# A change to a kernel

A Trainium2 kernel in Tile for eight cores. Each change is traced through the code before it is run; then its result is given, and at the end why.

## The reference

~~~python
import jax, jax.numpy as jnp
from jax import lax
import numpy as np
D_MODEL = 2048
BATCH = 1
SEQ = 256
DEPTH = 1
D_MIX = D_MODEL
CONV_W = D_MIX // 2
CONV_GROUPS = 16
GLA_HEADS = 4
GLA_DV = D_MIX - CONV_W
HEAD_V = GLA_DV // GLA_HEADS
GLA_DK = GLA_DV // 2
HEAD_K = GLA_DK // GLA_HEADS
GATE_RANK = 16
GATE_TAU = 16
CHUNK = 64
CONV_K = 3
D_FF = 5632
EPS = 1e-6
D_IN = 3 * CONV_W + 2 * GLA_DK + 2 * GLA_DV + GATE_RANK
kernel_name = "hybrid_conv_gla_convffn_adaln"
def rmsnorm(x, w):
    x32 = x.astype(jnp.float32)
    y = x32 * lax.rsqrt(jnp.mean(x32 * x32, axis=-1, keepdims=True) + EPS)
    return (y * w.astype(jnp.float32)).astype(x.dtype)
def causal_dwconv3(u, w):
    s = u.shape[1]
    up = jnp.pad(u, ((0, 0), (CONV_K - 1, 0), (0, 0)))
    return up[:, :s] * w[0] + up[:, 1:s + 1] * w[1] + up[:, 2:] * w[2]
def gla_chunked(q, k, v, log_a):
    bsz, s, h, dk = q.shape
    dv = v.shape[-1]
    nc = s // CHUNK
    def to_chunks(t):
        return t.reshape(bsz, nc, CHUNK, h, t.shape[-1]).transpose(1, 0, 3, 2, 4).astype(jnp.float32)
    mask = jnp.tril(jnp.ones((CHUNK, CHUNK), dtype=bool))[None, None, :, :, None]
    def step(state, inp):
        qc, kc, vc, gc = inp
        b = jnp.cumsum(gc, axis=2)
        diff = b[:, :, :, None, :] - b[:, :, None, :, :]
        decay = jnp.exp(jnp.where(mask, diff, -jnp.inf))
        scores = jnp.einsum('bhid,bhjd,bhijd->bhij', qc, kc, decay)
        o = jnp.einsum('bhij,bhje->bhie', scores, vc) + jnp.einsum('bhid,bhde->bhie', qc * jnp.exp(b), state)
        b_last = b[:, :, -1:, :]
        state = jnp.exp(b_last[:, :, 0, :])[..., None] * state + jnp.einsum(
            'bhjd,bhje->bhde', kc * jnp.exp(b_last - b), vc)
        return state, o
    state0 = jnp.zeros((bsz, h, dk, dv), jnp.float32)
    _, o = lax.scan(step, state0, (to_chunks(q), to_chunks(k), to_chunks(v), to_chunks(log_a)))
    return o.transpose(1, 0, 3, 2, 4).reshape(bsz, s, h, dv)
def hybrid_mixer(h, w_in, conv_w, gate_w2, gate_b, gla_norm_w, w_out):
    bsz, s, _ = h.shape
    proj = h @ w_in
    splits = np.cumsum([CONV_W, CONV_W, CONV_W, GLA_DK, GLA_DK, GLA_DV, GLA_DV])
    cb, cc, cx, q, k, v, r, a_lr = jnp.split(proj, splits, axis=-1)
    y_conv = cb * causal_dwconv3(cc * cx, conv_w)
    log_a = jax.nn.log_sigmoid((a_lr @ gate_w2 + gate_b).astype(jnp.float32)) / GATE_TAU
    q = q.reshape(bsz, s, GLA_HEADS, HEAD_K) * (HEAD_K ** -0.5)
    k = k.reshape(bsz, s, GLA_HEADS, HEAD_K)
    v = v.reshape(bsz, s, GLA_HEADS, HEAD_V)
    log_a = log_a.reshape(bsz, s, GLA_HEADS, HEAD_K)
    o = gla_chunked(q, k, v, log_a).astype(h.dtype)
    o = rmsnorm(o, gla_norm_w) * jax.nn.silu(r.reshape(bsz, s, GLA_HEADS, HEAD_V))
    y_gla = o.reshape(bsz, s, GLA_DV)
    return jnp.concatenate([y_conv, y_gla], axis=-1) @ w_out
def conv_ffn(h, w_up, ffn_conv_w, w_down):
    u = causal_dwconv3(h @ w_up, ffn_conv_w)
    g, val = jnp.split(u, 2, axis=-1)
    return (jax.nn.silu(g) * val) @ w_down
def setup_float32(seed: int = 0) -> dict:
    key = jax.random.key(0)
    ks = jax.random.split(key, 20)
    n = jax.random.normal
    f = jnp.float32
    L = DEPTH
    return {
        "x": n(ks[0], (BATCH, SEQ, D_MODEL), f),
        "c": n(ks[1], (BATCH, D_MODEL), f),
        "w_mod": n(ks[2], (L, D_MODEL, 6 * D_MODEL), f) * (0.5 * D_MODEL ** -0.5),
        "b_mod": 0.01 * n(ks[3], (L, 6 * D_MODEL), f),
        "mix_pre_w": 1.0 + 0.05 * n(ks[4], (L, D_MODEL), f),
        "mix_post_w": 1.0 + 0.05 * n(ks[5], (L, D_MODEL), f),
        "w_in": n(ks[6], (L, D_MODEL, D_IN), f) * D_MODEL ** -0.5,
        "conv_w": n(ks[7], (L, CONV_K, CONV_W), f) * CONV_K ** -0.5,
        "gate_w2": n(ks[8], (L, GATE_RANK, GLA_DK), f) * GATE_RANK ** -0.5,
        "gate_b": 0.01 * n(ks[9], (L, GLA_DK), f),
        "gla_norm_w": 1.0 + 0.05 * n(ks[10], (L, HEAD_V), f),
        "w_out": n(ks[11], (L, D_MIX, D_MODEL), f) * D_MIX ** -0.5,
        "ffn_pre_w": 1.0 + 0.05 * n(ks[12], (L, D_MODEL), f),
        "ffn_post_w": 1.0 + 0.05 * n(ks[13], (L, D_MODEL), f),
        "w_up": n(ks[14], (L, D_MODEL, 2 * D_FF), f) * D_MODEL ** -0.5,
        "ffn_conv_w": n(ks[15], (L, CONV_K, 2 * D_FF), f) * CONV_K ** -0.5,
        "w_down": n(ks[16], (L, D_FF, D_MODEL), f) * D_FF ** -0.5,
    }
def reference_float32(x, c, w_mod, b_mod, mix_pre_w, mix_post_w, w_in, conv_w, gate_w2, gate_b, gla_norm_w,
              w_out, ffn_pre_w, ffn_post_w, w_up, ffn_conv_w, w_down):
    c_act = jax.nn.silu(c)
    for l in range(DEPTH):
        mod = (c_act @ w_mod[l] + b_mod[l])[:, None, :]
        sh_m, sc_m, g_m, sh_f, sc_f, g_f = jnp.split(mod, 6, axis=-1)
        h = rmsnorm(x, mix_pre_w[l]) * (1 + sc_m) + sh_m
        y = hybrid_mixer(h, w_in[l], conv_w[l], gate_w2[l], gate_b[l], gla_norm_w[l], w_out[l])
        x = x + g_m * rmsnorm(y, mix_post_w[l])
        h = rmsnorm(x, ffn_pre_w[l]) * (1 + sc_f) + sh_f
        y = conv_ffn(h, w_up[l], ffn_conv_w[l], w_down[l])
        x = x + g_f * rmsnorm(y, ffn_post_w[l])
    return x
_drawn_inputs = setup_float32
def setup_float32(seed=0):
    import zlib
    import numpy as np
    out = dict(_drawn_inputs(seed))
    spreads = {}
    factors = {'b_mod': 3.431,
     'mix_post_w': 3.486,
     'gate_b': 8.0,
     'gla_norm_w': 7.809,
     'ffn_pre_w': 2.985,
     'ffn_post_w': 3.92}
    for name, (base, spread) in spreads.items():
        noise = np.random.default_rng([zlib.crc32(name.encode()), seed]).standard_normal(out[name].shape)
        drawn = base * np.exp(spread * noise) if base else spread * noise
        out[name] = __import__('jax').numpy.asarray(drawn.astype(out[name].dtype))
    for name, factor in factors.items():
        out[name] = (out[name] * factor).astype(out[name].dtype)
    return out
def setup_inputs():
    return {k: jnp.asarray(v).astype(jnp.bfloat16) for k, v in setup_float32(0).items()}
def reference(**inputs):
    out = reference_float32(**{k: v.astype(jnp.float32) for k, v in inputs.items()})
    return jax.tree.map(lambda v: v.astype(jnp.bfloat16), out)
~~~

## The kernel

This version passes the check below. Parts that the changes do not touch are left out, as marked.

~~~python
import numpy as np
import ml_dtypes
import concourse.bass as bass
import concourse.tile as tile
from concourse import mybir
BF = mybir.dt.bfloat16
F32 = mybir.dt.float32
ALU = mybir.AluOpType
ACTF = mybir.ActivationFunctionType
EPS = 1e-6
D = 2048
DFF = 5632
GROUPS = [list(range(8))]
QK_SCALE = 128.0 ** -0.5
def input_shard_spec():
    return {
        "w_out": (None, ("core_a", "core_b", "hbm"), None),
        "w_down": (None, ("core_a", "core_b", "hbm"), None),
    }
def _level_masks():
    j = np.arange(128)[:, None]
    i = np.arange(128)[None, :]
    m = np.zeros((128, 8, 128), np.float32)
    for l in range(7):
        b = 1 << l
        m[:, l + 1, :] = (i // (2 * b) == j // (2 * b)) & ((i // b) % 2 == 1) & ((j // b) % 2 == 0)
    m[:, 0, :] = i == j
    return (m * QK_SCALE).astype(ml_dtypes.bfloat16)
def kernel(tc, ins, outs):
    nc = tc.nc
    out = outs[0]
    V, S, P, G = nc.vector, nc.scalar, nc.tensor, nc.gpsimd
    ET = mybir.EngineType
    ident_d = nc.inline_tensor(np.eye(128, dtype=ml_dtypes.bfloat16), "ident")
# ... lines 35 to 44 left out
    with ExitStack() as es:
        wp = es.enter_context(tc.tile_pool(name="wp", bufs=1))
        t8 = es.enter_context(tc.tile_pool(name="t8", bufs=3))
        cp = es.enter_context(tc.tile_pool(name="cp", bufs=1))
        mp = es.enter_context(tc.tile_pool(name="mp", bufs=2))
        rp = es.enter_context(tc.tile_pool(name="rp", bufs=1))
        ps = es.enter_context(tc.tile_pool(name="ps", bufs=4, space=bass.MemoryType.PSUM))
        mA_rx = rp.tile([128, 8, 4], F32, name="mA_rx")
        mB_rx = rp.tile([128, 8, 2], F32, name="mB_rx")
        mS_rx = rp.tile([128, 8, 2], F32, name="mS_rx")
        mH_rx = rp.tile([128, 8, 2], F32, name="mH_rx")
        mC_rx = rp.tile([128, 8, 2], F32, name="mC_rx")
        y_rx = [rp.tile([128, 8, 256], BF, name=f"y_rx{i}") for i in range(2)]
        h_rx = rp.tile([128, 16, 256], BF, name="h_rx")
        f_rx = [t[:].rearrange("p a b -> p (a b)") for t in y_rx]
# ... lines 60 to 64 left out
        def send(dst, src, **kw):
            sm = next(sems)
            inc = cc.remote_dma_broadcast_einops(dst, src, remote_sem=sm, **kw)
            cc.wait_inc(sm, inc, acquire=[dst])
        def allgather(dst, src):
            send(dst, src, repeat="R p f -> S p R f")
        chain = []
        DEPTH = 3
        SYNC = mybir.DependencyInfo(mybir.DependencyClass.Sync, mybir.DependencyReason.DATA)
        todo = []
        held = []
        def load(dst, src):
            todo.append((dst, src))
        def hold(inst):
            held.append(inst)
        def issue(n=1000):
            for dst, src in todo[:n]:
                i = nc.sync.dma_start(out=dst, in_=src)
                if len(chain) >= DEPTH:
                    tc.add_manual_dep(i.ins, chain[-DEPTH].ins.name, SYNC, reason="pace")
                while held:
                    tc.add_manual_dep(i.ins, held.pop().ins.name, SYNC, reason="send first")
                chain.append(i)
            del todo[:n]
        def small(dst, src):
            return nc.sync.dma_start(out=dst, in_=src)
        epsc = cp.tile([128, 1], F32, name="epsc")
        G.memset(epsc[:], EPS)
        def rsqrt(dst, src, scale=1.0):
            S.activation(dst, src, ACTF.Ln, bias=epsc[0:dst.shape[0], :], scale=scale)
            S.activation(dst, dst, ACTF.Exp, scale=-0.5)
        def bank(tag="b", bufs=None):
            return ps.tile([128, 512], F32, tag=tag, name=tag, **({"bufs": bufs} if bufs else {}))
        def joint():
            S.preload_act_table_set("natural_log_exp_and_others")
        def silu_set():
            S.preload_act_table(ACTF.Silu)
        ident = cp.tile([128, 128], BF, name="ident")
        identf = cp.tile([128, 128], F32, name="identf")
        masks = cp.tile([128, 8, 128], BF, name="masks")
        selt = cp.tile([128, 240], BF, name="selt")
        blkt = cp.tile([128, 128], F32, name="blkt")
        isgla = cp.tile([128, 1], mybir.dt.int32, name="isgla")
        crow = cp.tile([128, 16], BF, name="crow")
        cact = cp.tile([128, 16], BF, name="cact")
        browA = cp.tile([1, 512], BF, name="browA")
        browB = cp.tile([1, 4, 256], BF, name="browB")
        one1 = cp.tile([1, 1], BF, name="one1")
        onesD = cp.tile([128, 128], BF, name="onesD")
        onesH = cp.tile([128, 128], BF, name="onesH")
        vr1 = cp.tile([16, 128], BF, name="vr1")
        vrows = cp.tile([96, 128], BF, name="vrows")
        vecs = cp.tile([128, 96], F32, name="vecs")
        prew = cp.tile([128, 16], F32, name="prew")
        gw = cp.tile([32, 128], BF, name="gw")
        xown = cp.tile([32, 2048], BF, name="xown")
        alr = cp.tile([32, 256], BF, name="alr")
        act = cp.tile([128, 6, 256], BF, name="act")
        wA = wp.tile([128, 16, 512], BF, tag="mAC", name="wA")
        wB = wp.tile([128, 16, 768], BF, tag="mBwd", name="wB")
        win = wp.tile([128, 12544], BF, tag="winwg", name="win")
        wa = win[:, 0:256].rearrange("p (k f) -> p k f", f=16)
        wq = win[:, 256:2304].rearrange("p (k f) -> p k f", f=128)
        wk = win[:, 2304:4352].rearrange("p (k f) -> p k f", f=128)
        w1 = win[:, 4352:8448].rearrange("p (k f) -> p k f", f=256)
        w2 = win[:, 8448:12544].rearrange("p (k f) -> p k f", f=256)
        wout = wp.tile([128, 2, 2048], BF, name="wout")
        x_sb = t8.tile([128, 2, 2048], BF, tag="t8", name="x_sb")
        S_sb = cp.tile([128, 8, 2, 128], BF, name="S_sb")
        V.memset(S_sb[:, 0:2, :, :], 0.0)
        wsrc = S_sb[:, 0:2, :, :].rearrange("p a b c -> p (a b c)")
        def warm(n):
            bd = ps.tile([128, 512], F32, tag="tr", name="warm", bufs=2)
            for _ in range(n):
                P.matmul(bd[:], wsrc[:, 0:128], wsrc, start=True, stop=True)
# ... lines 140 to 144 left out
        S.dma_start(out=crow[:], in_=ins["c"][0].rearrange("(p k) -> p k", k=16))
        S.dma_start(out=ident[:], in_=ident_d[:, :])
# ... lines 147 to 177 left out
        S.dma_start(out=vr1[:], in_=rows("mix_pre_w"))
# ... lines 179 to 186 left out
            def gsmall(dst, src):
                G.dma_start(out=dst, in_=src)
# ... lines 189 to 203 left out
        xn = t8.tile([128, 2, 2048], BF, tag="t8", name="xn")
        sq = t8.tile([128, 2, 2048], BF, tag="t8", name="sq")
        ssx = cp.tile([128, 2], F32, name="ssx")
        rsx = cp.tile([128, 2], F32, name="rsx")
        ssp = cp.tile([128, 2, 2], F32, name="ssp")
        XC = 1152
# ... lines 210 to 217 left out
        xnT = t8.tile([128, 16, 256], BF, tag="t8", name="xnT")
        def mod_cols(w, c0, brow, ncol, krange, acc):
            for k in krange:
                if k == 0:
                    for j in range(ncol):
                        P.matmul(acc[:, j:j + 1], brow(j), one1[:], start=(j == 0), stop=False, skip_group_check=True)
                for j in range(ncol):
                    P.matmul(acc[:, j:j + 1], w[:, k, c0 + j * 128:c0 + (j + 1) * 128], cact[:, k:k + 1],
                             start=False, stop=(k == 15), skip_group_check=True)
        def mod_res(acc, ncol, nm):
            res = cp.tile([128, ncol], F32, name=nm)
            i = (S.copy if nm in ("mB", "mS", "mH") else V.tensor_copy)(res[:], acc[:, 0:ncol])
            return res, i
        warm(20)
        bv1 = ps.tile([128, 16], BF, tag="s", name="trv1", bufs=2)
        P.transpose(bv1[:, 0:16], vr1[:], ident[0:16, 0:16])
        S.copy(prew[:], bv1[:, 0:16])
        accA = bank()
        bA = lambda j: browA[0:1, j * 128:(j + 1) * 128]
        for h in range(2):
            for q in range(4):
                b = ps.tile([128, 4, 128], BF, tag=("tr", "s")[q // 2], name="tr", bufs=2)
                for t in range(4):
                    dt_ = 4 * q + t
                    P.transpose(b[:, t, :], xn[:, h, dt_ * 128:(dt_ + 1) * 128], ident[:])
                dst = xnT[:, 4 * q:4 * q + 4, h * 128:(h + 1) * 128]
                if h == 0 and q % 2 == 1:
                    S.copy(dst, b[:])
                else:
                    V.tensor_copy(dst, b[:])
            if h == 0:
                silu_set()
                S.activation(cact[:], crow[:], ACTF.Silu)
                joint()
        mod_cols(wA, 0, bA, 4, range(0, 16), accA)
        mA, mA_copy = mod_res(accA, 4, "mA")
        allgather(mA_rx[:], mA[:])
        hold(mA_copy)
        smalls()
        def late_vectors():
            bv = ps.tile([128, 96], BF, tag="tr", name="trv", bufs=2)
            P.transpose(bv[:, 0:96], vrows[:], ident[0:96, 0:96])
            V.tensor_copy(vecs[:], bv[:, 0:96])
        xT = cp.tile([128, 2, 2, 8, 16], F32, name="xT")
        def own_x():
            V.tensor_copy(identf[:], ident[:])
            bx = bank()
            for j in range(2):
                for c in range(8):
                    t, pos = 2 * c + j, 8 * j + c
                    P.matmul(bx[:, pos * 32:(pos + 1) * 32], xown[:, t * 128:(t + 1) * 128], ident[0:32, 0:32],
                             start=True, stop=True)
            S.copy(xT[:].rearrange("p h a b c -> p (a b) h c"), bx[:].rearrange("p (q h c) -> p q h c", h=2, c=16))
        warm(8)
        preA = cp.tile([128, 16], F32, name="preA")
        V.scalar_tensor_tensor(preA[:], mA_rx[:, 4:8, :].rearrange("p a b -> p (a b)"), 1.0, prew[:],
                               ALU.add, ALU.mult)
        shm = mA_rx[:, 0:4, :].rearrange("p a b -> p (a b)")
        hT = t8.tile([128, 16, 256], BF, tag="t8", name="hT")
        for t in range(16):
            if t % 3 == 2:
                S.activation(hT[:, t, :], xnT[:, t, :], ACTF.Identity, bias=shm[:, t:t + 1], scale=preA[:, t:t + 1])
            else:
                V.tensor_scalar(hT[:, t, :], xnT[:, t, :], preA[:, t:t + 1], shm[:, t:t + 1], ALU.mult, ALU.add)
        def proj(dst, w, c0, m):
            for k in range(16):
                P.matmul(dst, w[:, k, c0:c0 + m], hT[:, k, :], start=(k == 0), stop=(k == 15))
                yield
        def run(g, n=1000):
            for _ in range(n):
                if next(g, 0) == 0:
                    return
        def seq(*gs):
            for g in gs:
                for _ in g:
                    yield 1
        ba = bank()
        bq = bank()
        qg = proj(bq[:, 0:256], wq, 0, 128)
        for k in range(16):
            for h in range(2):
                P.matmul(ba[:, h * 16:(h + 1) * 16], hT[:, k, h * 128:(h + 1) * 128], wa[:, k, :],
                         start=(k == 0 and h == 0), stop=(k == 15), skip_group_check=True)
            run(qg, 1)
        alt = cp.tile([128, 32], BF, name="alt")
        V.tensor_copy(alt[:], ba[:, 0:32])
        kg = proj(bq[:, 256:512], wk, 0, 128)
        run(kg, 3)
        bat = ps.tile([16, 256], BF, tag="tr", name="bat", bufs=2)
        for h in range(2):
            P.transpose(bat[:, h * 128:(h + 1) * 128], alt[:, h * 16:(h + 1) * 16], ident[:])
        V.tensor_copy(alr[0:16, :], bat[:])
        run(kg, 4)
        bg = bank()
        P.matmul(bg[:, 0:256], gw[0:17, :], alr[0:17, :], start=True, stop=True)
        run(kg)
        z = t8.tile([128, 256], F32, tag="m2", name="z", bufs=6)
        zn = t8.tile([128, 256], F32, tag="m2", name="zn", bufs=6)
        ga = cp.tile([128, 256], F32, name="ga")
        qk = cp.tile([128, 2, 256], BF, name="qk")
        S.copy(qk[:, 0, :], bq[:, 0:256])
        S.activation(z[:], bg[:, 0:256], ACTF.Abs)
        S.activation(zn[:], z[:], ACTF.Exp, scale=-1.0)
        S.activation(zn[:], zn[:], ACTF.Ln, bias=1.0)
        V.scalar_tensor_tensor(ga[:], bg[:, 0:256], 0.0, zn[:], ALU.min, ALU.subtract)
        S.copy(qk[:, 1, :], bq[:, 256:512])
        S.activation(ga[:], ga[:], ACTF.Exp, scale=1.0 / 16)
        b1 = [bank(), None]
        b2 = [bank(), None]
        def projh(b, w, h):
            for t in range(2):
                for k in range(16):
                    P.matmul(b[:, t * 128:(t + 1) * 128], w[:, k, t * 128:(t + 1) * 128],
                             hT[:, k, h * 128:(h + 1) * 128], start=(k == 0), stop=(k == 15))
                    yield 1
        dA = seq(projh(b1[0], w1, 0), projh(b2[0], w2, 0))
        qp = cp.tile([128, 256], BF, name="qp")
        kq = cp.tile([128, 256], BF, name="kq")
        vc = cp.tile([128, 2, 256], BF, name="vc")
        vt = cp.tile([128, 2, 256], BF, name="vt")
        Ts = [ga]
        V.tensor_tensor(qp[:], qk[:, 0, :], ga[:], ALU.mult)
        G.tensor_copy(kq[:], qk[:, 1, :])
        lev = [ps.tile([128, 2, 2, 128], F32, tag="s", name=f"lev{i}", bufs=2) for i in range(4)]
        def smm(l, lhs, rhs):
            for h in range(2):
                P.matmul(lev[l // 2][:, l % 2, h, :], lhs[:, h * 128:(h + 1) * 128],
                         rhs[:, h * 128:(h + 1) * 128], start=True, stop=True)
        def half(h):
            return slice(h * 128, h * 128 + 128)
        def pair_view(b):
            return b[:, 0:256].rearrange("p (t s) -> p t s", t=2)
        def v_tok(h):
            bt = ps.tile([128, 2, 128], BF, tag="tr", name="trvt", bufs=2)
            for t in range(2):
                P.transpose(bt[:, t, :], vc[:, t, half(h)], ident[:])
            S.copy(vt[:, h, :], bt[:].rearrange("p a b -> p (a b)"))
        run(dA, 8)
        smm(0, qk[:, 1, :], qk[:, 0, :])
        for l in range(7):
            if l == 4:
                S.copy(vc[:, :, half(0)], pair_view(b1[0]))
                late_vectors()
            run(dA, 8)
            if l == 6:
                v_tok(0)
            smm(l + 1, kq, qp)
            B = 1 << l
            nb = 256 // (2 * B)
            qv = qp[:].rearrange("p (n t b) -> p n t b", t=2, b=B)
            kv = kq[:].rearrange("p (n t b) -> p n t b", t=2, b=B)
            tv = Ts[l][:].rearrange("p (n t) -> p n t", t=2)
            V.tensor_tensor(qv[:, :, 1, :], qv[:, :, 1, :], tv[:, :, 0].unsqueeze(2).to_broadcast([128, nb, B]), ALU.mult)
            G.tensor_tensor(kv[:, :, 0, :], kv[:, :, 0, :], tv[:, :, 1].unsqueeze(2).to_broadcast([128, nb, B]), ALU.mult)
            if l < 6:
                T2 = cp.tile([128, nb], F32, name=f"T{l}")
                V.tensor_tensor(T2[:], tv[:, :, 0], tv[:, :, 1], ALU.mult)
                Ts.append(T2)
            if l % 2 == 0:
                i = l // 2
                V.tensor_tensor(S_sb[:, 2 * i:2 * i + 2, :, :], lev[i][:],
                                masks[:, 2 * i:2 * i + 2, :].unsqueeze(2).to_broadcast([128, 2, 2, 128]), ALU.mult)
        b1[1], b2[1] = bank(), bank()
        dB = seq(projh(b1[1], w1, 1), projh(b2[1], w2, 1))
        sr = cp.tile([128, 2, 256], BF, name="sr")
        u = t8.tile([128, 2, 256], F32, tag="m2", name="u", bufs=6)
        cv = t8.tile([128, 2, 256], F32, tag="m2", name="cv", bufs=6)
        bos = [bank("s", 2), bank("s", 2)]
        osq = cp.tile([128, 512], BF, name="osq")
        bss = [None, None]
        rso = cp.tile([128, 256], F32, name="rso")
        og = cp.tile([128, 2, 256], BF, name="og")
        yg = cp.tile([128, 2, 256], BF, name="yg")
        y = cp.tile([128, 2, 256], BF, name="y")
        ysend = [t8.tile([128, 8, 16, 16], BF, tag="ys", name=f"ys{i}", bufs=2) for i in range(2)]
        S128 = cp.tile([128, 128], BF, name="S128")
        sg_t = [None, None]
        def conv_in(h):
            hs = half(h)
            V.tensor_tensor(u[:, :, hs], vc[:, :, hs], pair_view(b2[h]), ALU.mult)
            for t in range(2):
                G.tensor_scalar(cv[:, t, hs], u[:, t, hs], vecs[:, 54 + t:55 + t], None, ALU.mult)
        def sigmoid_in(h):
            rc = t8.tile([128, 256], F32, tag="m2", name="rc", bufs=6)
            sg_t[h] = rc
            V.tensor_scalar(rc[:], b2[h][:, 0:256], -1.0, 80.0, ALU.mult, ALU.min)
        def sigmoid(h):
            rc = sg_t[h]
            S.activation(rc[:], rc[:], ACTF.Exp)
            S.activation(rc[:], rc[:], ACTF.Ln, bias=1.0)
            S.activation(rc[:], rc[:], ACTF.Exp, scale=-1.0)
        def conv_mix(h):
            lo, hs = h * 128, half(h)
            for t in range(2):
                for sft, kk in ((1, 1), (2, 0)):
                    a = max(lo, sft)
                    V.scalar_tensor_tensor(cv[:, t, a:lo + 128], u[:, t, a - sft:lo + 128 - sft],
                                           vecs[:, 50 + 2 * kk + t:51 + 2 * kk + t], cv[:, t, a:lo + 128],
                                           ALU.mult, ALU.add)
            V.tensor_tensor(y[:, :, hs], qk[:, :, hs], cv[:, :, hs], ALU.mult)
        def gate_mix(h):
            V.tensor_tensor(sr[:, :, half(h)], pair_view(b2[h]), sg_t[h][:].rearrange("p (t s) -> p t s", t=2), ALU.mult)
            for d in range(2):
                V.scalar_tensor_tensor(og[:, d, half(h)], bos[h][:, d * 128:(d + 1) * 128],
                                       vecs[:, 48 + d:49 + d], sr[:, d, half(h)], ALU.mult, ALU.mult)
        def gla_mix(h):
            hs = half(h)
            V.tensor_tensor(yg[:, :, hs], og[:, :, hs], rso[:, hs].unsqueeze(1).to_broadcast([128, 2, 128]), ALU.mult)
            V.copy_predicated(y[:, :, hs], isgla[:].unsqueeze(2).to_broadcast([128, 2, 128]), yg[:, :, hs])
        def attend(h):
            for d in range(2):
                o_ = bos[h][:, d * 128:(d + 1) * 128]
                for l in range(8):
                    P.matmul(o_, vt[:, h, d * 128:(d + 1) * 128], S_sb[:, l, h, :], start=(l == 0),
                             stop=(l == 7 and h == 0))
                if h == 1:
                    P.matmul(o_, vt[:, 0, d * 128:(d + 1) * 128], S128[:], start=False, stop=True)
            S.activation(osq[:, h * 256:(h + 1) * 256], bos[h][:, 0:256], ACTF.Square)
        def norm(h):
            bss[h] = ps.tile([128, 512], F32, tag="tr", name="bss", bufs=2)
            for d in range(2):
                P.matmul(bss[h][:, 0:128], onesH[:], osq[:, h * 256 + d * 128:h * 256 + (d + 1) * 128],
                         start=(d == 0), stop=(d == 1))
            rsqrt(rso[:, half(h)], bss[h][:, 0:128])
        def w_out(h, qs, on_act):
            for q in qs:
                b = ps.tile([128, 512], F32, tag="tr", name="wob", bufs=2) if q % 2 else bank()
                for a in range(4):
                    pos = 4 * q + a
                    dt_ = 2 * (pos % 8) + pos // 8
                    for f in range(2):
                        P.matmul(b[:, a * 128:(a + 1) * 128], wout[:, f, dt_ * 128:(dt_ + 1) * 128], y[:, f, half(h)],
                                 start=(f == 0), stop=(f == 1))
                dst = ysend[h][:, :, 4 * q:4 * q + 4, :].rearrange("p r a t -> p a r t")
                src = b[:].rearrange("p (a r t) -> p a r t", a=4, t=16)
                i = (S.copy if q in on_act else V.tensor_copy)(dst, src)
            return i
        def y_send(h):
            send(y_rx[h][:], ysend[h][:].rearrange("p r a b -> p r (a b)"), rearrange="R p S f -> S p R f")
        def mod_ag(c0, q, nm, rx, tag):
            acc = ps.tile([128, 512], F32, tag=tag, name="acc" + nm, bufs=2)
            mod_cols(wB, c0, lambda j: browB[0:1, q, j * 128:(j + 1) * 128], 2, range(16), acc)
            res, _ = mod_res(acc, 2, nm)
            allgather(rx[:], res[:])
        sigmoid_in(0)
        conv_in(0)
        sigmoid(0)
        b128 = bank()
        P.matmul(b128[:, 0:128], kq[:, 0:128], qp[:, 128:256], start=True, stop=True)
        V.tensor_scalar(S128[:], b128[:, 0:128], QK_SCALE, None, ALU.mult)
        run(dB, 8)
        attend(0)
        run(dB, 8)
        norm(0)
        conv_mix(0)
        gate_mix(0)
        run(dB, 16)
        S.copy(vc[:, :, half(1)], pair_view(b1[1]))
        run(dB, 16)
        mod_ag(0, 0, "mB", mB_rx, "tr")
        run(dB)
        v_tok(1)
        gla_mix(0)
        conv_in(1)
        sigmoid_in(1)
        w_out(0, (0, 1), (0, 1))
        sigmoid(1)
        hold(w_out(0, (2, 3), ()))
        y_send(0)
        attend(1)
        mod_ag(256, 2, "mS", mS_rx, "tr")
        norm(1)
        conv_mix(1)
        gate_mix(1)
        gla_mix(1)
        own_x()
        wdn = wp.tile([128, 6, 2048], BF, tag="mBwd", name="wdn")
        wug = wp.tile([128, 16, 704], BF, tag="winwg", name="wug")
        wuv = wp.tile([128, 16, 704], BF, name="wuv")
        wC = wp.tile([128, 16, 256], BF, tag="mAC", name="wC")
# ... lines 498 to 505 left out
        for f in range(5):
            load(wdn[:, f, :], wd[f * 128:(f + 1) * 128, :])
        load(wdn[64:128, 5, :], wd[640:704, :])
        issue(1)
        small(selt[:], sel_d[:, :])
        small(blkt[:], blk_d[:, :])
        small(browB[:, 3, :], bmod[:, bass.ds(pid * 256 + 10240, 256)])
        v3 = lambda ap: ap.rearrange("p (a b) -> p a b", b=16)
        bc_d = lambda t_: t_[:].rearrange("p a b -> p (a b)").unsqueeze(2).to_broadcast([128, 16, 16])
        bc_t = lambda ap: ap.unsqueeze(1).to_broadcast([128, 16, 16])
        jc = lambda ap: ap.rearrange("p c j -> p j c")
        vjc = lambda c0: vecs[:, c0:c0 + 16].rearrange("p (c j) -> p j c", j=2)
        gm = cp.tile([128, 2, 8], F32, name="gm")
        f2A = cp.tile([128, 2, 8], F32, name="f2A")
        shf = cp.tile([128, 2, 8], F32, name="shf")
        x1 = [cp.tile([128, 16, 16], F32, name=f"x1{h}") for h in range(2)]
        x1t = [cp.tile([128, 256], F32, name=f"x1t{h}") for h in range(2)]
        def square(src, tag):
            s2 = cp.tile([128, 16, 16], BF, name=f"s2{tag}")
            S.activation(s2[:], src, ACTF.Square)
            return s2
        def rms(s2, tag):
            bs = bank()
            for t in range(16):
                P.matmul(bs[:, 0:16], onesD[:], s2[:, t, :], start=(t == 0), stop=(t == 15))
            rs = cp.tile([128, 16], F32, name=f"rs{tag}")
            rsqrt(rs[:], bs[:, 0:16])
            return rs
        def y_sum(h):
            b = bank()
            for s in range(8):
                P.matmul(b[:, 0:256], ident[:], y_rx[h][:, s, :], start=(s == 0), stop=(s == 7))
            s2 = square(v3(b[:, 0:256]), f"y{h}")
            V.tensor_tensor(x1[h][:], v3(b[:, 0:256]), bc_d(gm), ALU.mult)
            return s2
        def x_mid(h, ry):
            X = x1[h][:]
            V.tensor_tensor(X, X, bc_t(ry[:]), ALU.mult)
            i = V.tensor_tensor(X, X, xT[:, h, :, :, :].rearrange("p a b c -> p (a b) c"), ALU.add)
            return square(X, f"x{h}"), i
        def h_out(h, r2):
            h2 = t8.tile([128, 16, 16], F32, tag="m2", name="h2", bufs=6)
            h2b = cp.tile([128, 16, 16], BF, name=f"h2b{h}")
            V.tensor_tensor(h2[:], x1[h][:], bc_d(f2A), ALU.mult)
            V.tensor_tensor(h2[:], h2[:], bc_t(r2[:]), ALU.mult)
            V.tensor_tensor(h2b[:], h2[:], bc_d(shf), ALU.add)
            allgather(hh_rx[h], h2b[:].rearrange("p a b -> p (a b)"))
        V.tensor_tensor(gm[:], jc(mB_rx[:]), vjc(0), ALU.mult)
        V.scalar_tensor_tensor(f2A[:], jc(mS_rx[:]), 1.0, vjc(16), ALU.add, ALU.mult)
        sy = y_sum(0)
        w_out(1, (0, 1), (0,))
        ry = rms(sy, "y0")
        sx, xi = x_mid(0, ry)
        w_out(1, (2, 3), (2,))
        y_send(1)
        issue(4)
        hold(xi)
        mod_ag(512, 1, "mH", mH_rx, "s")
        rx = rms(sx, "x0")
        V.tensor_copy(shf[:], jc(mH_rx[:]))
        h_out(0, rx)
        sy = y_sum(1)
        ry = rms(sy, "y1")
        sx, _ = x_mid(1, ry)
        rx = rms(sx, "x1")
        h_out(1, rx)
        issue()
        silu_set()
        kpos = lambda k: (k % 2) * 8 + k // 2
        def hk(k, h=None):
            p_ = kpos(k)
            r_ = slice(0, 16) if h is None else slice(8 * h, 8 * h + 8)
            return h_rx[:, r_, p_ * 16:(p_ + 1) * 16]
        def conv_tile(b, vcol, step_, nm):
            wv = [vecs[:, vcol + step_ * i:vcol + step_ * i + 1] for i in range(3)]
            a_ = mp.tile([128, 256], F32, name=nm)
            S.activation(a_[:], b, ACTF.Copy, scale=wv[2])
            V.scalar_tensor_tensor(a_[:, 1:], b[:, 0:255], wv[1], a_[:, 1:], ALU.mult, ALU.add)
            V.scalar_tensor_tensor(a_[:, 2:], b[:, 0:254], wv[0], a_[:, 2:], ALU.mult, ALU.add)
            return a_
        def gate(t, bg_, bv_):
            ag = conv_tile(bg_, 56 + t, 5, "ag")
            av = conv_tile(bv_, 71 + t, 5, "av")
            sg = mp.tile([128, 256], F32, name="sg")
            S.activation(sg[:], ag[:], ACTF.Silu)
            V.tensor_tensor(act[:, t, :], sg[:], av[:], ALU.mult)
        up_banks = {}
        def up_alloc(t, tags):
            up_banks[t] = [ps.tile([128, 512], F32, tag=g, name="up", bufs=4 if g == "b" else 2) for g in tags]
        def up_mm(t, k, h=None):
            lo, n = (0, 256) if h is None else (h * 128, 128)
            for half_, w in ((0, wug), (1, wuv)):
                P.matmul(up_banks[t][half_][:, lo:lo + n], w[:, k, t * 128:(t + 1) * 128], hk(k, h),
                         start=(k == 0 and lo == 0), stop=(k == 15), skip_group_check=True)
        def up_gate(t):
            gate(t, up_banks[t][0][:, 0:256], up_banks[t][1][:, 0:256])
# ... lines 602 to 621 left out
        sg = mp.tile([128, 256], F32, name="sg")
# ... lines 623 to 642 left out
        fsend = [t8.tile([128, 2048], BF, tag="ys", name=f"fs{c}", bufs=2) for c in range(2)]
        gfB = cp.tile([128, 256], F32, name="gfB")
        dbank = {}
        def down_mm(h, c, fs, first, last):
            if first:
                dbank[h, c] = bank()
            b = dbank[h, c]
            for n, f in enumerate(fs):
                P.matmul(b[:], act[:, f, h * 128:(h + 1) * 128], wdn[:, f, c * 512:(c + 1) * 512],
                         start=(first and n == 0), stop=(last and n == len(fs) - 1))
        def down_out(h, c):
            b = dbank[h, c]
            m = c * 512 + 256
            V.tensor_copy(fsend[h][:, c * 512:m], b[:, 0:256])
            return S.copy(fsend[h][:, m:(c + 1) * 512], b[:, 256:512])
        def down(h, c):
            down_mm(h, c, range(6), True, True)
            return down_out(h, c)
        def fx(h, c0, c1):
            send(f_rx[h][:, c0 * 512:c1 * 512], fsend[h][:, c0 * 512:c1 * 512], rearrange="R (S t) f -> S (R t) f")
        gfp = cp.tile([128, 2, 8], F32, name="gfp")
        gfl = t8.tile([128, 2, 8, 16], F32, tag="m2", name="gfl", bufs=6)
        V.tensor_tensor(gfp[:], jc(mC_rx[:]), vjc(32), ALU.mult)
        V.tensor_copy(gfl[:], gfp[:].unsqueeze(3).to_broadcast([128, 2, 8, 16]))
        def gfprep():
            bgf = bank()
            for j in range(2):
                P.matmul(bgf[:, j * 128:(j + 1) * 128], gfl[:, j, :, :].rearrange("p c t -> p (c t)"), identf[:],
                         start=True, stop=True)
            S.copy(gfB[:], bgf[:, 0:256])
        def zsum(h, b, cs):
            for c in cs:
                P.matmul(b[:, 0:256], selt[:, 112 - c * 16:240 - c * 16], f_rx[h][:, c * 256:(c + 1) * 256],
                         start=(c == 0), stop=(c == 7))
        def final_a(h, bz):
            fsq = cp.tile([128, 256], BF, name=f"fsq{h}")
            ssf = cp.tile([128, 1], F32, name=f"ssf{h}")
            S.activation(fsq[:], bz[:, 0:256], ACTF.Square, accum_out=ssf[:])
            zg = t8.tile([128, 256], F32, tag="m2", name="zg", bufs=6)
            V.tensor_tensor(zg[:], bz[:, 0:256], gfB[:], ALU.mult)
            return ssf, zg
        def final_b(h, ssf, zg, parts):
            bst = bank()
            P.matmul(bst[:, 0:1], blkt[:], ssf[:], start=True, stop=True)
            rsf = cp.tile([128, 1], F32, name=f"rsf{h}")
            rsqrt(rsf[:], bst[:, 0:1], 1.0 / D)
            fin = cp.tile([128, 256], BF, name=f"fin{h}")
            V.scalar_tensor_tensor(fin[:], zg[:], rsf[:], x1t[h][:], ALU.mult, ALU.add)
            o_rx = hh_rx[h]
            n = 8 // parts
# ... lines 693 to 696 left out
            def store(after):
                for i in range(parts):
                    cs = slice(i * n, i * n + n)
                    st = (nc.sync, nc.scalar)[i].dma_start(
                        out=out[0, h * 128:(h + 1) * 128, i * n * 256:(i + 1) * n * 256].rearrange(
                            "t (c f) -> t c f", c=n),
                        in_=o_rx[:, cs, :])
                    if after is not None:
                        tc.add_manual_dep(st.ins, after.ins.name, SYNC, reason="exchange first")
# ... lines 706 to 737 left out
~~~

## The check

Each version is built for the chip and then run in the instruction-level simulator with its race detector on. The run must end, and the outputs must be finite and agree with the reference within bounds. A version can fail by a data race, a semaphore race, a deadlock, NaN or inf, wrong values, a read of memory that it has not written, or a refusal by the build. The simulator fills memory that was never written with NaN and refuses most reads of bytes that still belong to an earlier tile. Tile gives a tile its slot at its first write; tiles of one tag take their slots in the order in which the code first writes them, while other ready work may be reordered; a deadlock over slots is found when the kernel is built. The race detector takes semaphore waits and drains, with what follows from them, as order. Queue order serves between TensorE's matmuls and transposes, except in the row-tile case below; on another engine it does not order a compute instruction's write after an earlier compute instruction's read, whatever the distance. It also counts as data races, when nothing orders them, two engines on one PSUM bank and 32-partition quadrant, reads included; two matmuls from different row tiles of one tiling mode into one bank and quadrant; and two Pool instructions in which different Q7 cores both read or both write the same 16 partitions, the cores being counted from each operand's start partition. A wait on an engine's compute instruction covers its earlier compute instructions. Most reads of SBUF or PSUM bytes last written under another tensor's name are refused, padding included.

## Change 1, to the kernel above

~~~diff
--- before.py
+++ after.py
@@ -232,6 +232,8 @@
         bv1 = ps.tile([128, 16], BF, tag="s", name="trv1", bufs=2)
         P.transpose(bv1[:, 0:16], vr1[:], ident[0:16, 0:16])
         S.copy(prew[:], bv1[:, 0:16])
+        silu_set()
+        S.activation(cact[:], crow[:], ACTF.Silu)
         accA = bank()
         bA = lambda j: browA[0:1, j * 128:(j + 1) * 128]
         for h in range(2):
@@ -241,14 +243,13 @@
                     dt_ = 4 * q + t
                     P.transpose(b[:, t, :], xn[:, h, dt_ * 128:(dt_ + 1) * 128], ident[:])
                 dst = xnT[:, 4 * q:4 * q + 4, h * 128:(h + 1) * 128]
-                if h == 0 and q % 2 == 1:
+                if h == 1 and q % 2 == 1:
                     S.copy(dst, b[:])
                 else:
                     V.tensor_copy(dst, b[:])
             if h == 0:
-                silu_set()
-                S.activation(cact[:], crow[:], ACTF.Silu)
-                joint()
+                V.tensor_copy(identf[:], ident[:])
+        joint()
         mod_cols(wA, 0, bA, 4, range(0, 16), accA)
         mA, mA_copy = mod_res(accA, 4, "mA")
         allgather(mA_rx[:], mA[:])
@@ -260,7 +261,6 @@
             V.tensor_copy(vecs[:], bv[:, 0:96])
         xT = cp.tile([128, 2, 2, 8, 16], F32, name="xT")
         def own_x():
-            V.tensor_copy(identf[:], ident[:])
             bx = bank()
             for j in range(2):
                 for c in range(8):
@@ -268,7 +268,7 @@
                     P.matmul(bx[:, pos * 32:(pos + 1) * 32], xown[:, t * 128:(t + 1) * 128], ident[0:32, 0:32],
                              start=True, stop=True)
             S.copy(xT[:].rearrange("p h a b c -> p (a b) h c"), bx[:].rearrange("p (q h c) -> p q h c", h=2, c=16))
-        warm(8)
+        warm(3)
         preA = cp.tile([128, 16], F32, name="preA")
         V.scalar_tensor_tensor(preA[:], mA_rx[:, 4:8, :].rearrange("p a b -> p (a b)"), 1.0, prew[:],
                                ALU.add, ALU.mult)
@@ -293,24 +293,28 @@
                     yield 1
         ba = bank()
         bq = bank()
+        bk = bank()
         qg = proj(bq[:, 0:256], wq, 0, 128)
-        for k in range(16):
+        def alr_mm(k):
             for h in range(2):
                 P.matmul(ba[:, h * 16:(h + 1) * 16], hT[:, k, h * 128:(h + 1) * 128], wa[:, k, :],
                          start=(k == 0 and h == 0), stop=(k == 15), skip_group_check=True)
+        for k in range(8):
+            alr_mm(k)
             run(qg, 1)
+        for k in range(8, 16):
+            alr_mm(k)
         alt = cp.tile([128, 32], BF, name="alt")
         V.tensor_copy(alt[:], ba[:, 0:32])
-        kg = proj(bq[:, 256:512], wk, 0, 128)
-        run(kg, 3)
+        run(qg, 4)
         bat = ps.tile([16, 256], BF, tag="tr", name="bat", bufs=2)
         for h in range(2):
             P.transpose(bat[:, h * 128:(h + 1) * 128], alt[:, h * 16:(h + 1) * 16], ident[:])
         V.tensor_copy(alr[0:16, :], bat[:])
-        run(kg, 4)
+        run(qg)
         bg = bank()
         P.matmul(bg[:, 0:256], gw[0:17, :], alr[0:17, :], start=True, stop=True)
-        run(kg)
+        run(proj(bk[:, 0:256], wk, 0, 128))
         z = t8.tile([128, 256], F32, tag="m2", name="z", bufs=6)
         zn = t8.tile([128, 256], F32, tag="m2", name="zn", bufs=6)
         ga = cp.tile([128, 256], F32, name="ga")
@@ -320,24 +324,31 @@
         S.activation(zn[:], z[:], ACTF.Exp, scale=-1.0)
         S.activation(zn[:], zn[:], ACTF.Ln, bias=1.0)
         V.scalar_tensor_tensor(ga[:], bg[:, 0:256], 0.0, zn[:], ALU.min, ALU.subtract)
-        S.copy(qk[:, 1, :], bq[:, 256:512])
         S.activation(ga[:], ga[:], ACTF.Exp, scale=1.0 / 16)
-        b1 = [bank(), None]
-        b2 = [bank(), None]
-        def projh(b, w, h):
-            for t in range(2):
-                for k in range(16):
+        kq = cp.tile([128, 256], BF, name="kq")
+        S.copy(kq[:], bk[:, 0:256])
+        S.copy(qk[:, 1, :], bk[:, 0:256])
+        silu_set()
+        b1 = [bank(), bank()]
+        b2 = [bank(), bank()]
+        def projh(b, w, h, k0):
+            for k in range(k0, k0 + 8):
+                for t in range(2):
                     P.matmul(b[:, t * 128:(t + 1) * 128], w[:, k, t * 128:(t + 1) * 128],
-                             hT[:, k, h * 128:(h + 1) * 128], start=(k == 0), stop=(k == 15))
+                             hT[:, k, h * 128:(h + 1) * 128], start=(k == 0 and t == 0), stop=(k == 15),
+                             skip_group_check=True)
                     yield 1
-        dA = seq(projh(b1[0], w1, 0), projh(b2[0], w2, 0))
+        pv = [[projh(b1[h], w1, h, k0) for k0 in (0, 8)] for h in range(2)]
+        pr = [[projh(b2[h], w2, h, k0) for k0 in (0, 8)] for h in range(2)]
         qp = cp.tile([128, 256], BF, name="qp")
-        kq = cp.tile([128, 256], BF, name="kq")
         vc = cp.tile([128, 2, 256], BF, name="vc")
         vt = cp.tile([128, 2, 256], BF, name="vt")
         Ts = [ga]
         V.tensor_tensor(qp[:], qk[:, 0, :], ga[:], ALU.mult)
-        G.tensor_copy(kq[:], qk[:, 1, :])
+        T0 = cp.tile([128, 128], F32, name="T0")
+        gav = ga[:].rearrange("p (n t) -> p n t", t=2)
+        G.tensor_tensor(T0[:], gav[:, :, 0], gav[:, :, 1], ALU.mult)
+        Ts.append(T0)
         lev = [ps.tile([128, 2, 2, 128], F32, tag="s", name=f"lev{i}", bufs=2) for i in range(4)]
         def smm(l, lhs, rhs):
             for h in range(2):
@@ -352,13 +363,15 @@
             for t in range(2):
                 P.transpose(bt[:, t, :], vc[:, t, half(h)], ident[:])
             S.copy(vt[:, h, :], bt[:].rearrange("p a b -> p (a b)"))
-        run(dA, 8)
-        smm(0, qk[:, 1, :], qk[:, 0, :])
+        slots = [(), (pv[0][0],), (pv[0][0],), (pv[1][0],), (pv[0][1],), (pv[0][1],), (pr[0][0],)]
+        smm(0, kq[:], qk[:, 0, :])
         for l in range(7):
-            if l == 4:
+            for g in slots[l]:
+                run(g, 8)
+            if l == 3:
+                late_vectors()
+            if l == 5:
                 S.copy(vc[:, :, half(0)], pair_view(b1[0]))
-                late_vectors()
-            run(dA, 8)
             if l == 6:
                 v_tok(0)
             smm(l + 1, kq, qp)
@@ -369,7 +382,7 @@
             tv = Ts[l][:].rearrange("p (n t) -> p n t", t=2)
             V.tensor_tensor(qv[:, :, 1, :], qv[:, :, 1, :], tv[:, :, 0].unsqueeze(2).to_broadcast([128, nb, B]), ALU.mult)
             G.tensor_tensor(kv[:, :, 0, :], kv[:, :, 0, :], tv[:, :, 1].unsqueeze(2).to_broadcast([128, nb, B]), ALU.mult)
-            if l < 6:
+            if 0 < l < 6:
                 T2 = cp.tile([128, nb], F32, name=f"T{l}")
                 V.tensor_tensor(T2[:], tv[:, :, 0], tv[:, :, 1], ALU.mult)
                 Ts.append(T2)
@@ -377,8 +390,6 @@
                 i = l // 2
                 V.tensor_tensor(S_sb[:, 2 * i:2 * i + 2, :, :], lev[i][:],
                                 masks[:, 2 * i:2 * i + 2, :].unsqueeze(2).to_broadcast([128, 2, 2, 128]), ALU.mult)
-        b1[1], b2[1] = bank(), bank()
-        dB = seq(projh(b1[1], w1, 1), projh(b2[1], w2, 1))
         sr = cp.tile([128, 2, 256], BF, name="sr")
         u = t8.tile([128, 2, 256], F32, tag="m2", name="u", bufs=6)
         cv = t8.tile([128, 2, 256], F32, tag="m2", name="cv", bufs=6)
@@ -395,8 +406,6 @@
         def conv_in(h):
             hs = half(h)
             V.tensor_tensor(u[:, :, hs], vc[:, :, hs], pair_view(b2[h]), ALU.mult)
-            for t in range(2):
-                G.tensor_scalar(cv[:, t, hs], u[:, t, hs], vecs[:, 54 + t:55 + t], None, ALU.mult)
         def sigmoid_in(h):
             rc = t8.tile([128, 256], F32, tag="m2", name="rc", bufs=6)
             sg_t[h] = rc
@@ -408,15 +417,21 @@
             S.activation(rc[:], rc[:], ACTF.Exp, scale=-1.0)
         def conv_mix(h):
             lo, hs = h * 128, half(h)
+            for t, E in ((1, G), (0, V)):
+                E.tensor_scalar(cv[:, t, hs], u[:, t, hs], vecs[:, 54 + t:55 + t], None, ALU.mult)
             for t in range(2):
                 for sft, kk in ((1, 1), (2, 0)):
                     a = max(lo, sft)
                     V.scalar_tensor_tensor(cv[:, t, a:lo + 128], u[:, t, a - sft:lo + 128 - sft],
                                            vecs[:, 50 + 2 * kk + t:51 + 2 * kk + t], cv[:, t, a:lo + 128],
                                            ALU.mult, ALU.add)
+        def conv_out(h):
+            hs = half(h)
             V.tensor_tensor(y[:, :, hs], qk[:, :, hs], cv[:, :, hs], ALU.mult)
         def gate_mix(h):
-            V.tensor_tensor(sr[:, :, half(h)], pair_view(b2[h]), sg_t[h][:].rearrange("p (t s) -> p t s", t=2), ALU.mult)
+            if h == 1:
+                V.tensor_tensor(sr[:, :, half(h)], pair_view(b2[h]), sg_t[h][:].rearrange("p (t s) -> p t s", t=2),
+                                ALU.mult)
             for d in range(2):
                 V.scalar_tensor_tensor(og[:, d, half(h)], bos[h][:, d * 128:(d + 1) * 128],
                                        vecs[:, 48 + d:49 + d], sr[:, d, half(h)], ALU.mult, ALU.mult)
@@ -459,35 +474,37 @@
             mod_cols(wB, c0, lambda j: browB[0:1, q, j * 128:(j + 1) * 128], 2, range(16), acc)
             res, _ = mod_res(acc, 2, nm)
             allgather(rx[:], res[:])
-        sigmoid_in(0)
+        run(pr[0][0])
+        run(pr[0][1])
+        S.activation(sr[:, :, half(0)], pair_view(b2[0]), ACTF.Silu)
+        joint()
         conv_in(0)
-        sigmoid(0)
-        b128 = bank()
+        conv_mix(0)
+        attend(0)
+        run(pv[1][0])
+        run(pv[1][1])
+        norm(0)
+        b128 = bank("s", 2) if False else ps.tile([128, 512], F32, tag="tr", name="b128", bufs=2)
         P.matmul(b128[:, 0:128], kq[:, 0:128], qp[:, 128:256], start=True, stop=True)
-        V.tensor_scalar(S128[:], b128[:, 0:128], QK_SCALE, None, ALU.mult)
-        run(dB, 8)
-        attend(0)
-        run(dB, 8)
-        norm(0)
-        conv_mix(0)
         gate_mix(0)
-        run(dB, 16)
+        conv_out(0)
+        gla_mix(0)
+        S.activation(S128[:], b128[:, 0:128], ACTF.Copy, scale=QK_SCALE)
+        run(pr[1][0])
         S.copy(vc[:, :, half(1)], pair_view(b1[1]))
-        run(dB, 16)
-        mod_ag(0, 0, "mB", mB_rx, "tr")
-        run(dB)
-        v_tok(1)
-        gla_mix(0)
+        w_out(0, (0, 1), (0, 1))
+        hold(w_out(0, (2, 3), (2,)))
+        y_send(0)
+        run(pr[1][1])
         conv_in(1)
         sigmoid_in(1)
-        w_out(0, (0, 1), (0, 1))
         sigmoid(1)
-        hold(w_out(0, (2, 3), ()))
-        y_send(0)
+        v_tok(1)
+        conv_mix(1)
+        mod_ag(0, 0, "mB", mB_rx, "tr")
         attend(1)
-        mod_ag(256, 2, "mS", mS_rx, "tr")
         norm(1)
-        conv_mix(1)
+        conv_out(1)
         gate_mix(1)
         gla_mix(1)
         own_x()
@@ -506,7 +523,7 @@
         for f in range(5):
             load(wdn[:, f, :], wd[f * 128:(f + 1) * 128, :])
         load(wdn[64:128, 5, :], wd[640:704, :])
-        issue(1)
+        issue()
         small(selt[:], sel_d[:, :])
         small(blkt[:], blk_d[:, :])
         small(browB[:, 3, :], bmod[:, bass.ds(pid * 256 + 10240, 256)])
@@ -551,17 +568,16 @@
             V.tensor_tensor(h2b[:], h2[:], bc_d(shf), ALU.add)
             allgather(hh_rx[h], h2b[:].rearrange("p a b -> p (a b)"))
         V.tensor_tensor(gm[:], jc(mB_rx[:]), vjc(0), ALU.mult)
-        V.scalar_tensor_tensor(f2A[:], jc(mS_rx[:]), 1.0, vjc(16), ALU.add, ALU.mult)
         sy = y_sum(0)
+        mod_ag(256, 2, "mS", mS_rx, "tr")
+        ry = rms(sy, "y0")
         w_out(1, (0, 1), (0,))
-        ry = rms(sy, "y0")
         sx, xi = x_mid(0, ry)
+        rx = rms(sx, "x0")
         w_out(1, (2, 3), (2,))
         y_send(1)
-        issue(4)
-        hold(xi)
         mod_ag(512, 1, "mH", mH_rx, "s")
-        rx = rms(sx, "x0")
+        V.scalar_tensor_tensor(f2A[:], jc(mS_rx[:]), 1.0, vjc(16), ALU.add, ALU.mult)
         V.tensor_copy(shf[:], jc(mH_rx[:]))
         h_out(0, rx)
         sy = y_sum(1)
@@ -569,7 +585,6 @@
         sx, _ = x_mid(1, ry)
         rx = rms(sx, "x1")
         h_out(1, rx)
-        issue()
         silu_set()
         kpos = lambda k: (k % 2) * 8 + k // 2
         def hk(k, h=None):
@@ -672,8 +687,10 @@
             S.copy(gfB[:], bgf[:, 0:256])
         def zsum(h, b, cs):
             for c in cs:
-                P.matmul(b[:, 0:256], selt[:, 112 - c * 16:240 - c * 16], f_rx[h][:, c * 256:(c + 1) * 256],
-                         start=(c == 0), stop=(c == 7))
+                i = c // 2
+                o = 112 - 16 * (c % 2)
+                P.matmul(b[32 * i:32 * i + 32, 0:256], selt[:, o:o + 32], f_rx[h][:, c * 256:(c + 1) * 256],
+                         start=(c % 2 == 0), stop=(c % 2 == 1), tile_position=(0, 32 * i))
         def final_a(h, bz):
             fsq = cp.tile([128, 256], BF, name=f"fsq{h}")
             ssf = cp.tile([128, 1], F32, name=f"ssf{h}")
~~~

### Trace

1. The hunks, in diff order.
 - `silu_set()` and the `cact` Silu move before the transposes, `joint()` after them; S takes the odd-q copies of h==1; `identf` is copied earlier.
 - `own_x` loses the `identf` copy; `warm(8)` becomes `warm(3)`.
 - `bk` is a new bank (tag "b"); q/k projections are reordered.
 - `kq` comes from S; `projh` is split by k range over `b1`/`b2`; Pool makes `T0`.
 - Level loop: new `slots`, `late_vectors` at 3, `vc` copy at 5, T2 only for 0<l<6.
 - `cv` scaling moves into `conv_mix`; `conv_out` is split off; `gate_mix(0)` skips `sr`.
 - Second half reordered: Silu for half 0, `b128` in tag "tr", `y_send(0)` before mB.
 - `issue()` emits all loads at once; mS goes after `y_sum(0)`; `hold(xi)` goes.
 - `zsum` uses 32-column tiles.

2. `cact`/`identf`. `cact` is written by S from `crow` before `mod_cols` reads it. `identf` has one writer, from the loaded `ident`, and its printed reader is `gfprep`. Copies run between `silu_set()` and `joint()`; the Trainium skill says copy is in every table set. `mod_cols` uses no ACT function.

3. q/k. `alr_mm` for k=0..7 interleaves 8 of qg's 16 steps, k=8..15 follow, then `run(qg, 4)`, then the remaining 4. `proj` yields None, and `None == 0` is false, so `run` does not stop early. `bq[:, 0:256]` is complete before its copy. `bk` is a separate bank, so its start clears nothing of q.

4. Does `projh` accumulate properly? Only (k==0, t==0) has start, clearing the whole bank's bits. t=1 at k=0 finds clear bits and overwrites; later k add. The Trainium skill describes just this idiom for disjoint columns. Each generator has 8×2=16 yields.
 - pv[0][0]: 8 at l=1, 8 at l=2. pv[0][1]: 8 at l=4, 8 at l=5.
 - `vc` half 0 is copied at l=5 after that `run`: all 32 matmuls are issued.
 - pv[1][0]: 8 at l=3, 8 after `attend(0)`, then pv[1][1], then the copy of half 1.
 - pr[0][0]: 8 at l=6, the rest and pr[0][1] before the Silu. pr[1][0], pr[1][1] precede `conv_in(1)`.
 No half is read short.

5. Tag "b", 4 slots, in first-write order: accA, ba, bq, bg, then bk (accA's), b1[0] (ba's), b1[1] (bq's, freed by the `qk` copy), b2[0] (bg's, freed by the `ga` op), b2[1] (bk's, freed by the two S copies). `wob` q=0 takes b1[0]'s (last read at l=5); q=2 takes b2[0]'s, read by Silu and `conv_in(0)`. `bx` takes b1[1]'s, copied before `w_out`; `y_sum(0)` takes the slot of `wob` q=0, read by its copy in `w_out(0, (0, 1), (0, 1))`. Each releasing read is written earlier. Tag "b" closes.

6. Tag "tr", from trv to bss1: trv, trvt, bss0, b128, wob1, wob3, trvt, accmB, bss1. wob1 waits for bss0's `rsqrt`, wob3 for the S128 activation; both are earlier. Tag "s": bos0 follows lev2 (read at l=4), bos1 follows lev3 (l=6); accmH follows bos0, read by `gate_mix(0)`. No cycle.

7. Levels. `Ts = [ga, T0]`; at l=1 `Ts[1]` is T0 with 128 entries and T2 has nb=64; at l=5 nb=4; l=6 reads `Ts[6]`. Indices match. T0 is a Pool op on SBUF only, and every core reads its own partitions. `smm(0, kq, qk)` reads unscaled `kq`, as the removed `qk[:, 1, :]` was; the in-place Pool scaling is ordered after it by Tile.

8. Convolution. `vecs` is written at l=3, before `conv_mix(0)`. In `conv_mix`, Pool writes cv t=1 and V t=0, before the V adds. For h=1, a-sft is 127 and 126, in `u` half 0, written by `conv_in(0)`. `conv_out` multiplies afterwards, and `gla_mix` follows it. Only one `rc` is made now: tag "m2" sees z, zn, u, cv, rc, h2, h2, within 6 slots plus released ones.

9. Half 0 gate. `sr` half 0 is Silu(b2[0]), equal to r times the old sigmoid. `sg_t[0]` is None but read only under h == 1. S and V both read bank b2[0]: Tile serializes two engines on a bank. `S128` is filled before `attend(1)`; `b128` uses `kq`/`qp` after level 6. Its operands hold the same values as before.

10. Is `issue()` a deadlock? `wdn` shares tag "mBwd", one slot, with `wB`. Its DMAs are now written before mS and mH, which still read `wB`. The slot comes at first write, so the `wdn` DMA must wait for `wB`'s release, after mH's matmuls. A cycle needs mS or mH to depend on `wdn` or a later load. Their inputs are `cact`, `wB`, `one1`, `browB` rows 2 and 1, and PSUM slots of the tags "tr" and "s"; `small(browB[:, 3, :])` has no slot to await. Manual deps point only from loads to `held` copies and to earlier loads, and with `hold(xi)` gone none points at work after mH. Ready work on other engines may go ahead of the parked DMA. mH's PE predecessors (`rms`, `w_out(1)`) need `y_rx[0]`, `mB_rx` and `xT`, none coming from a load. No cycle in the printed lines; the loads in 498 to 505 go to other tags, presumably released already (`win` after pr[1][1], `wA` long ago).

11. Exchanges. mA, y0, mB, mS, y1, mH, h0, h1: the same number of sends, each taking its own `next(sems)`, the same on all cores. `gm` waits mB_rx through `wait_inc(acquire=[dst])`; `f2A` moves after mH's trace but still before `h_out(0)` reads it. mS is sent before its reader, needing only `cact` and `wB`. No core waits on a send traced later.

12. `zsum`. Old output row: c*16+t, with `selt` ones evidently at column 112 + t. New: o is 112 or 96, m = t or 16+t, row 32i+16(c%2)+t = 16c+t. For c=0: 0..15; c=5: i=2, 64+16=80; c=7: 96+16=112. Column bound 112+32=144, under 240. Even c starts, odd c adds within the quadrant; the Trainium skill gives the zero region as bank × written quadrants, so quadrants stay independent. K=128 gives one row tile throughout; column tiles may share a bank. Output start partition 32i agrees with `tile_position=(0, 32 * i)`. The callers are left out; ascending c suffices. Legal and equal.

13. Forecast. Nothing certain to fail was found. The riskiest new access is the `wdn` load written ahead of the last `wB` reads; it is closed by the slot rule, with no dependency from mH back to a load. The column tiling is second, closed by the matching start partition. A pass is expected, with remaining doubt on the build's slot handling.

Verdict before the run: it passes the check (chance of passing: 75 in 100).

### Result

The version passed the check.

## Why change 1 passed

A near version gave wrong values:

~~~text
AssertionError: relative error 3.001619e-01 > 2e-2
assert 0.30016194763448195 < 0.02
~~~

From that version to this one:

~~~diff
--- before.py
+++ after.py
@@ -482,4 +482,5 @@
         conv_mix(0)
         attend(0)
+        run(pv[1][0])
         run(pv[1][1])
         norm(0)
~~~

One place that can break is the split of the value projection for half 1 over two generators. `projh` yields inside `for t in range(2)`, so each `pv` generator has 8×2 = 16 matmuls. `slots` gives `pv[1][0]` one entry, at l=3, and `run(g, 8)` takes 8 of them, which are k=0..3. The line `run(pv[1][0])` after `attend(0)` takes the other 8, k=4..7. Then `run(pv[1][1])` adds k=8..15, before `S.copy(vc[:, :, half(1)], pair_view(b1[1]))`.

The near version lacks that one line. There `b1[1]` sums only k=0..3 and k=8..15, 12 of the 16 terms, and `vc` half 1 carries that short sum into `conv_in(1)` and `v_tok(1)`. Every column had been overwritten at k=0, so the result is finite. The skill's PSUM page gives that rule: clear bits overwrite, set bits add. Nothing is unwritten or unordered, so only the comparison can object, and its message is the relative error 3.001619e-01 against 2e-2. The generator arithmetic comes from the code.

The trace in hindsight. The forecast was right. Step 4 decided it: it counts "8 at l=3, 8 after `attend(0)`", the very eight that the near version drops. Four side claims are false or incomplete. Step 10, "Manual deps point only from loads": `store` also adds one, from `st.ins` to `after.ins.name`; it comes after mH, so the no-cycle result stands. Step 11, mS "needing only `cact` and `wB`": `mod_cols` also reads `browB` row 2 and `one1`. Step 10's list of what `rms` and `w_out(1)` need leaves out `y` and `wout`; `w_out(0)` already reads all of `wout` before, so the no-cycle result stands. Step 8's list for tag "m2" leaves out `gfl` and `zg`, which are made later and which the change does not touch. Step 10's "presumably released already" and step 12's "evidently" for the ones of `selt`, with the unprinted `zsum` callers, rested on left-out lines. The pass settles the slot doubt over `wdn` and the column tiling for the simulator; no run on a chip is shown.

When a matmul accumulation is split into generators advanced in counted portions, add up the yields taken from each one before its bank is read; a missing portion of k that holds neither the starting nor the stopping matmul leaves finite, wrong sums.
